# A change to a kernel

A Trainium2 kernel in raw Bass. Each change is traced through the code before it is run; then its result is given, and at the end why.

## The inputs

From the reference program:

~~~python
D_MODEL = 1024
BATCH = 1
SEQ = 512
DEPTH = 1
DEC_BATCH = 1
DEC_SEQ = 32
PAST_LEN = 128
CHUNK = 64
Q_BLOCK = 128
H_A = 8
DH_A = 64
WA = H_A * DH_A
H_B = 8
DK_B = 64
DV_B = 128
QK_B = H_B * DK_B
V_B = H_B * DV_B
CONV_W = 4
CONV_DIM = 2 * QK_B + V_B
N_GROUPS = 4
EXPERTS_PER_GROUP = 8
N_EXPERTS = N_GROUPS * EXPERTS_PER_GROUP
TOP_K = 2
D_EXPERT = 512
MOE_BLOCK = 128
EPS = 1e-6
IN_SPLITS = (WA, WA, WA, H_A, QK_B, QK_B, V_B, H_B, H_B, V_B, D_MODEL, D_MODEL)
D_IN = 3 * WA + H_A + 2 * QK_B + V_B + 2 * H_B + V_B + 2 * D_MODEL
kernel_name = "fox_gdn_hier_moe_streaming_step"
_drawn_inputs = setup_inputs
def setup_inputs(seed: int = 0) -> dict:
    key = jax.random.key(seed)
    ks = jax.random.split(key, 32)
    f32 = jnp.float32
    L = DEPTH
    def nrm(k, shape, scale):
        return jax.random.normal(k, shape, f32) * scale
    def gain(k, shape):
        return 1.0 + 0.05 * jax.random.normal(k, shape, f32)
    dt = jnp.exp(jax.random.uniform(ks[13], (L, H_B), f32, math.log(0.001), math.log(0.1)))
    return {
        "x_prompt": nrm(ks[0], (BATCH, SEQ, D_MODEL), 1.0),
        "x_sample": nrm(ks[1], (DEC_BATCH, DEC_SEQ, D_MODEL), 1.0),
        "cache_fox_k": nrm(ks[2], (L, DEC_BATCH, PAST_LEN, H_A, DH_A), 1.0),
        "cache_fox_v": nrm(ks[3], (L, DEC_BATCH, PAST_LEN, H_A, DH_A), 1.0),
        "cache_fox_logf": jax.nn.log_sigmoid(1.0 + jax.random.normal(ks[4], (L, DEC_BATCH, PAST_LEN, H_A), f32)),
        "state_gdn": nrm(ks[5], (L, DEC_BATCH, H_B, DK_B, DV_B), 0.1),
        "state_gdn_conv": nrm(ks[6], (L, DEC_BATCH, CONV_W - 1, CONV_DIM), 1.0),
        "g_mix": gain(ks[7], (L, D_MODEL)),
        "w_in": nrm(ks[8], (L, D_MODEL, D_IN), D_MODEL ** -0.5),
        "b_f": 1.0 + 0.1 * jax.random.normal(ks[9], (L, H_A), f32),
        "g_qnorm": gain(ks[10], (L, DH_A)),
        "g_knorm": gain(ks[11], (L, DH_A)),
        "w_conv": nrm(ks[12], (L, CONV_W, CONV_DIM), CONV_W ** -0.5),
        "a_log": jnp.log(jax.random.uniform(ks[14], (L, H_B), f32, 1.0, 16.0)),
        "dt_bias": dt + jnp.log(-jnp.expm1(-dt)),
        "g_onorm": gain(ks[15], (L, DV_B)),
        "b_gate": nrm(ks[16], (L, 2 * D_MODEL), 0.1),
        "w_br_a": nrm(ks[17], (L, WA, D_MODEL), WA ** -0.5),
        "w_br_b": nrm(ks[18], (L, V_B, D_MODEL), V_B ** -0.5),
        "w_out": nrm(ks[19], (L, D_MODEL, D_MODEL), D_MODEL ** -0.5),
        "g_ffn": gain(ks[20], (L, D_MODEL)),
        "w_grp": nrm(ks[21], (L, D_MODEL, N_GROUPS), D_MODEL ** -0.5),
        "b_grp": nrm(ks[22], (L, N_GROUPS), 0.01),
        "w_exp": nrm(ks[23], (L, D_MODEL, N_EXPERTS), D_MODEL ** -0.5),
        "b_exp": nrm(ks[24], (L, N_EXPERTS), 0.01),
        "w_e1": nrm(ks[25], (L, N_EXPERTS, D_MODEL, D_EXPERT), D_MODEL ** -0.5),
        "w_e3": nrm(ks[26], (L, N_EXPERTS, D_MODEL, D_EXPERT), D_MODEL ** -0.5),
        "w_e2": nrm(ks[27], (L, N_EXPERTS, D_EXPERT, D_MODEL), D_EXPERT ** -0.5),
    }
def setup_inputs(seed=0):
    import zlib
    import numpy as np
    out = dict(_drawn_inputs(seed))
    spreads = {}
    factors = {'b_grp': 2.777, 'b_exp': 4.275}
    for name, (base, spread) in spreads.items():
        noise = np.random.default_rng([zlib.crc32(name.encode()), seed]).standard_normal(out[name].shape)
        drawn = base * np.exp(spread * noise) if base else spread * noise
        out[name] = __import__('jax').numpy.asarray(drawn.astype(out[name].dtype))
    for name, factor in factors.items():
        out[name] = (out[name] * factor).astype(out[name].dtype)
    return out
~~~

## The kernel

This version passes the check below. Parts that the changes do not touch are left out, as marked.

~~~python
from contextlib import ExitStack
import concourse.bass as bass
from concourse import mybir
DT = mybir.dt
F32, F32R, I32, U32 = DT.float32, DT.float32r, DT.int32, DT.uint32
ALU = mybir.AluOpType
ACT = mybir.ActivationFunctionType
AX = mybir.AxisListType
D = 1024
KD = D // 128
NS, NP = 32, 512
NT = NS + NP
HALF = NT // 2
TILES = [(0, NS)] + [(NS + 128 * i, 128) for i in range(NP // 128)]
# ... lines 15 to 41 left out
C_GB = C_GA + D
# ... lines 43 to 47 left out
class Marks:
    def __init__(self, sem, names):
        self.sem, self.at, self.made = sem, {n: i + 1 for i, n in enumerate(names)}, 0
    def mark(self, ins, name):
        self.made += 1
        assert self.at[name] == self.made, (name, self.at[name], self.made)
# ... lines 54 to 57 left out
    def __init__(self, eng, sem, start=0):
        self.eng, self.sem, self.n = eng, sem, start
# ... lines 60 to 95 left out
    def sem(self, name, ctx=None):
        s = self.nc.alloc_semaphore(name=name)
        if ctx is None:
            self.stage_sems.append(s)
        return s
# ... lines 101 to 114 left out
def build(nc, ins, outs):
    k = Kernel(nc, ins, outs)
    k.chains = {}
    with k.top:
        for which in ("vector", "scalar"):
# ... lines 120 to 124 left out
        k.table = nc.dram_tensor("token_rows", [NT, D], F32).ap()
        k.ytok = nc.dram_tensor("choice_rows", [4 * NT, D // 2], F32).ap()
# ... lines 127 to 132 left out
        rows = k.top.enter_context(ExitStack())
        with ExitStack() as mixer:
# ... lines 135 to 141 left out
            with ExitStack() as k.stream_ctx:
# ... lines 143 to 173 left out
                k.x = k.sb("x_rows", [128, 5, D], F32, rows)
# ... lines 175 to 178 left out
def start(k):
# ... lines 180 to 197 left out
    x = k.sb("x_in", [128, 5, D], F32, k.stage)
    k.junk = k.sb("nt_sq", [128, D], F32, k.stage)
    stat = k.sb("nt_stat", [128, 3, 5], F32, k.stage)
    xn = k.sb("nt_xn", [128, 2, D], F32, k.stage)
    g_mix = k.sb("g_mix_rows", [128, D], F32, k.stage)
    junk, rt, rr = k.junk, stat[:, 1], stat[:, 2]
# ... lines 204 to 206 left out
    gain, zeroed = k.sem("nt_gain"), k.sem("nt_zeroed")
    rms = k.sem("nt_rms")
    normed = k.sem("nt_normed")
    moved = k.sem("nt_moved")
    hi_done = k.sem("nt_hi")
    lo_done = k.sem("nt_lo")
    with nc.Block() as block:
        @block.vector
        def _(v):
# ... lines 216 to 231 left out
            def normalise(t):
                c0, n = TILES[t]
                v.wait_ge(rms, t + 1)
                c(nc.vector.reciprocal(rr[0:n, t:t + 1], rt[0:n, t:t + 1]))
                if t >= 2:
                    v.wait_ge(moved, t - 1)
                nc.vector.scalar_tensor_tensor(out=xn[0:n, t % 2, :], in0=x[0:n, t, :], scalar=rr[0:n, t:t + 1],
                                               in1=g_mix[0:n, :], op0=ALU.mult, op1=ALU.mult).then_inc(normed, 1)
# ... lines 240 to 242 left out
            for t, (c0, n) in enumerate(TILES):
                if t + 2 < 5:
                    normalise(t + 2)
                for b in range(2):
                    v.wait_ge(hi_done, 2 * t + b + 1)
                    nc.vector.tensor_tensor(k.xlo[:, 4 * b:4 * b + 4, c0:c0 + n],
                                            k.bank[4 + 2 * (t % 2) + b][:, 0:4 * n].rearrange("p (k n) -> p k n", k=4),
                                            k.xhi[:, 4 * b:4 * b + 4, c0:c0 + n].bitcast(F32),
                                            ALU.subtract).then_inc(lo_done, 1)
        @block.gpsimd
        def _(g):
# ... lines 254 to 258 left out
            g.memset(k.first_stream.raw[:, 0], 0.0).then_inc(zeroed, 1)
# ... lines 260 to 278 left out
        def _(sp):
            for t, (c0, n) in enumerate(TILES):
                src = i["x_sample"][0] if t == 0 else i["x_prompt"][0, 128 * (t - 1):128 * t, :]
                sp.dma_start(x[0:n, t, :], src).then_inc(x_loaded[t], 16)
                if t == 0:
                    sp.dma_start(g_mix[:], i["g_mix"].broadcast_to([128, D])).then_inc(gain, 16)
            sp.wait_ge(zeroed, 1)
# ... lines 286 to 307 left out
        def _(a):
            c = k.chain(a, "scalar")
            a.wait_ge(early, 1)
            def squares(t):
                c0, n = TILES[t]
                a.wait_ge(x_loaded[t], 16)
                c(nc.scalar.activation(junk[0:n, :], x[0:n, t, :], ACT.Square, accum_out=stat[0:n, 0, t:t + 1]))
                nc.scalar.activation(rt[0:n, t:t + 1], stat[0:n, 0, t:t + 1], ACT.Sqrt, bias=k.eps[0:n, :],
                                     scale=1.0 / D).then_inc(rms, 1)
            def high(t):
                c0, n = TILES[t]
                a.wait_ge(moved, t + 1)
                for b in range(2):
                    nc.scalar.activation(k.xhi[:, 4 * b:4 * b + 4, c0:c0 + n],
                                         k.bank[4 + 2 * (t % 2) + b][:, 0:4 * n].rearrange("p (k n) -> p k n", k=4),
                                         ACT.Copy).then_inc(hi_done, 1)
# ... lines 324 to 334 left out
        def _(pe):
            pe.wait_ge(ints, 1)
            for t, (c0, n) in enumerate(TILES):
                pe.wait_ge(normed, t + 1)
                if t >= 2:
                    pe.wait_ge(lo_done, 2 * (t - 1))
                for d in range(KD):
                    last = nc.tensor.transpose(k.bank[4 + 2 * (t % 2) + d // 4][:, (d % 4) * n:(d % 4) * n + n],
                                               xn[0:n, t % 2, 128 * d:128 * d + 128], k.ident[0:n, 0:n])
                last.then_inc(moved, 1)
# ... lines 345 to 352 left out
    k.rows = {"x": (k.xhi, k.xlo)}
# ... lines 354 to 357 left out
class Stream:
# ... lines 359 to 374 left out
        before = sum(1 for j in range(c) if self.emptier[j] == self.emptier[c])
# ... lines 376 to 390 left out
    def split_hi(self, a, c):
# ... lines 392 to 395 left out
        self.k.nc.scalar.activation(self.whi[:, c % OPS, 0:nk, :], self.raw[:, c % RAWS, 0:nk, :], ACT.Copy)\
# ... lines 397 to 437 left out
def w_in_cols(k, c0, n=128):
    return k.i["w_in"][0].rearrange("(k p) n -> p k n", p=128)[:, :, c0:c0 + n]
def convolved_projections(k):
# ... lines 441 to 445 left out
    with ExitStack() as ctx:
# ... lines 447 to 455 left out
        logged, rows, turned, copied = (k.sem("sm_" + n) for n in ("logged", "rows", "turned", "copied"))
# ... lines 457 to 468 left out
        with nc.Block() as block:
# ... lines 470 to 492 left out
            def _(pe):
                for d in range(KD):
                    s.part(pe, 0, 1, d)
                for c in range(NCC):
                    s.product(pe, c + 1)
                    if c == 4:
                        pe.wait_ge(rows, 1)
                        for t, (c0, n) in enumerate(TILES):
                            out = k.bank[5][0:NS, 0:96] if t == 0 else k.bank[4][:, 96 * (t - 1):96 * t]
                            last = nc.tensor.transpose(out, k.sT[:, c0:c0 + n], k.ident[0:96, 0:96])
                        last.then_inc(turned, 1)
# ... lines 504 to 508 left out
            def _(a):
# ... lines 510 to 514 left out
                c_(nc.scalar.activation(k.sm_coef[64:72, :], k.sm_coef[64:72, :], ACT.Copy, scale=-1.0))
                c_(nc.scalar.activation(k.gq[:], k.gq[:], ACT.Copy, scale=DH ** -0.5))
                s.split_hi(a, LEAD)
                for c in range(NCC):
# ... lines 519 to 522 left out
                    nc.scalar.activation(cin[:, c % 2, 3:3 + NS], s.bank(c + 1, 0)[:, 0:NS], ACT.Copy)
                    nc.scalar.activation(cin[:, c % 2, 6 + NS:6 + HALF], s.bank(c + 1, 0)[:, NS:HALF], ACT.Copy)\
# ... lines 525 to 527 left out
                    nc.scalar.activation(cin[:, c % 2, 6 + HALF:6 + NT], s.bank(c + 1, 1)[:, 0:HALF], ACT.Copy)\
# ... lines 529 to 539 left out
            def _(v):
# ... lines 541 to 553 left out
                for c in range(NCC):
# ... lines 555 to 559 left out
                    if c == 5:
                        v.wait_ge(turned, 1)
# ... lines 562 to 581 left out
class Norms:
    def __init__(self, k, name, items, sq, rt, pairs):
        self.k, self.items, self.sq, self.rt, self.pairs = k, items, sq, rt, pairs
        self.nsq, self.nrt, self.npairs = sq.shape[1], rt.shape[1], len(pairs)
        self.squared, self.summed, self.logged, self.rooted, self.scaled = (
            k.sem(f"{name}_{n}") for n in ("squared", "summed", "logged", "rooted", "scaled"))
    def square(self, g, j):
        T, c = self.items[j][0:2]
# ... lines 590 to 592 left out
        self.k.nc.gpsimd.tensor_tensor(self.sq[:, j % self.nsq, :], T[:, c, :], T[:, c, :], ALU.mult).then_inc(self.squared, 1)
    def sums(self, pe, group):
        for j in group:
            pe.wait_ge(self.squared, j + 1)
# ... lines 597 to 628 left out
    def scale(self, v, group):
        for j in group:
            T, c, f = self.items[j][0:3]
            v.wait_ge(self.rooted, j + 1)
            self.k.nc.vector.scalar_tensor_tensor(out=T[:, c, :], in0=T[:, c, :], scalar=f, in1=self.rt[:, j % self.nrt, :],
                                                  op0=ALU.mult, op1=ALU.mult).then_inc(self.scaled, 1)
def delta_net(k):
# ... lines 636 to 640 left out
    tiles = lambda r: [0] * 4 if r == 0 else [1, 2, 3, 4]
    width = lambda r: NS if r == 0 else 128
    rows = lambda a: slice(64 * a, 64 * a + 64)
# ... lines 644 to 652 left out
    with ExitStack() as ctx:
# ... lines 654 to 680 left out
        sem = lambda name: k.sem("g_" + name)
# ... lines 682 to 686 left out
        zeroed, unit, blocks_in, solved, flipped, back = (sem(n) for n in ("zeroed", "unit", "blocks_in", "solved", "flipped", "back"))
# ... lines 688 to 708 left out
        before, after = lambda t: S[:, (t + 1) % 2], lambda t: S[:, t % 2]
# ... lines 710 to 716 left out
        with nc.Block() as block:
            @block.sync
            def _(sp):
# ... lines 720 to 746 left out
                for r in range(1, 5):
                    for w, made, rows_out, gone in ((0, mt_m, k.mt_rows, mt_out), (1, at_m, k.at_rows, at_out)):
                        for a in A:
                            made.wait(sp, (r, a))
# ... lines 751 to 766 left out
                sp.wait_ge(zeroed, 2)
# ... lines 768 to 791 left out
            def _(pe):
# ... lines 793 to 798 left out
                for t, (c0, n) in enumerate(TILES):
# ... lines 800 to 807 left out
                def score(r):
# ... lines 809 to 815 left out
                    for u in P4:
                        for a in A:
                            h, c = heads(r, a)[u], cols(tiles(r)[u])
# ... lines 819 to 836 left out
                    for u in P4:
                        for a in A:
                            h, c = heads(r, a)[u], cols(tiles(r)[u])
# ... lines 840 to 1028 left out
            def _(v):
# ... lines 1030 to 1053 left out
                for r in R:
                    w = width(r)
                    for a in A:
# ... lines 1057 to 1059 left out
                        for u in P4:
                            h, t, o = heads(r, a)[u], tiles(r)[u], slice(u * w, u * w + w)
# ... lines 1062 to 1132 left out
            def _(s):
                act = nc.scalar.activation
                def keep(name):
                    for c, h in fill.halves(name):
# ... lines 1137 to 1141 left out
                        act(dst, s_.bank(c, h)[:, 0:HALF], ACT.Copy if i < 4 else ACT.Silu).then_inc(s_.emptied_of(c), 1)
# ... lines 1143 to 1155 left out
                for r in R:
                    w = width(r)
                    for a in A:
# ... lines 1159 to 1161 left out
                        for u in P4:
                            h, t, o = heads(r, a)[u], tiles(r)[u], slice(u * w, u * w + w)
# ... lines 1164 to 1176 left out
                def keep_values(t, b):
                    w = width(t)
                    vT.wait(s, (t, b))
                    vgot.mark(act(vt[0:w, 512 * b:512 * b + 512], J[0:w, :], ACT.Copy), (t, b))
                def keep_inner(t):
                    w = width(t)
                    wsum.wait(s, t)
                    wgot.mark(act(inner(t)[:, :, 0:w], J[:, 0:4 * w].rearrange("p (u n) -> p u n", u=4), ACT.Copy, scale=-1.0), t)
                def keep_out(t):
                    w = width(t)
                    for a in A:
                        osum.wait(s, (t, a))
                        out.mark(act(k.yb[:, a::2, cols(t)], O[a][:, 0:4 * w].rearrange("p (u n) -> p u n", u=4), ACT.Copy),
# ... lines 1190 to 1216 left out
                for t in chunks:
                    low_m.wait(s, t)
                    lowa_c.mark(act(low[0:64], B[0][0:64, 0:256].rearrange("p (u n) -> p u n", u=8), ACT.Copy), t)
                    lowb_c.mark(act(low[64:128], B[1][64:128, 0:256].rearrange("p (u n) -> p u n", u=8), ACT.Copy), t)
# ... lines 1221 to 1223 left out
                    cross_c.mark(act(cross[64:128], B[4][64:128].rearrange("p (u n) -> p u n", u=8), ACT.Copy), t)
# ... lines 1225 to 1237 left out
            def _(g):
# ... lines 1239 to 1250 left out
                gp.memset(Xs[:], 0.0).then_inc(zeroed, 1)
                gp.memset(Xt[:], 0.0).then_inc(zeroed, 1)
# ... lines 1253 to 1333 left out
def head_rows(k):
# ... lines 1335 to 1352 left out
    with nc.Block() as block:
        @block.sync
        def _(sp):
# ... lines 1356 to 1361 left out
            for t, (c0, n) in enumerate(TILES):
# ... lines 1363 to 1380 left out
        def _(pe):
# ... lines 1382 to 1384 left out
            def turn(t, bank, src, turned, copied):
                c0, n = TILES[t]
                if t >= 2:
                    pe.wait_ge(copied, t - 1)
                for c in range(4):
                    last = nc.tensor.transpose(bank[t % 2][0:n, 128 * c:128 * c + 128], src[:, c, c0:c0 + n], k.ident[:])
                last.then_inc(turned, 1)
# ... lines 1392 to 1467 left out
        def _(a):
# ... lines 1469 to 1474 left out
            def keep_values(t):
                n = TILES[t][1]
                a.wait_ge(tv, t + 1)
                nc.scalar.activation(vt[0:n, t, :], bv[t % 2][0:n, :], ACT.Copy).then_inc(vc, 1)
            def high(h):
                a.wait_ge(gate, h + 1)
                nc.scalar.activation(k.ybh[:, h, :], k.yb[:, h, :], ACT.Copy).then_inc(hi, 1)
            c = k.chain(a, "scalar")
            c(nc.scalar.activation(k.bgate[:], k.bgate[:], ACT.Copy, scale=0.5))
# ... lines 1484 to 1506 left out
def fox_heads(k):
# ... lines 1508 to 1524 left out
    masked, bias, biasc, score, biased, probs, scaled, turned, turnedc, out, outh, outl = (
        k.sem("f_" + n) for n in ("masked", "bias", "biasc", "score", "biased", "probs", "scaled", "turned", "turnedc",
                                  "out", "outh", "outl"))
    low_heads = k.sem("f_low_heads")
    S, T, O, Z = k.bank[2:4], k.bank[4:6], k.bank[6], k.bank[7]
    sides = [(a, f) for a in A for f in (slice(0, SK), slice(SK, NK))]
    with nc.Block() as block:
        @block.gpsimd
        def _(g):
            def mask(j):
# ... lines 1535 to 1537 left out
                if 0 < t < 4:
                    g.wait_ge(biased, j)
# ... lines 1540 to 1556 left out
        def _(pe):
# ... lines 1558 to 1568 left out
            def scores(j):
                p, t = items[j]
                n, nk, blocks = sizes(t)
                c0 = TILES[t][0]
                if j >= 1:
                    pe.wait_ge(biased, j)
                for a in A:
                    b = slice(64 * a, 64 * a + 64)
                    keys = kTs[b, p, :] if t == 0 else fT[b, 4 + p, NS:NS + nk]
                    last = nc.tensor.matmul(S[a][0:n, 0:nk], fT[b, p, c0:c0 + n], keys, start=True, stop=True)
                last.then_inc(score, 1)
            def turn(j):
# ... lines 1581 to 1585 left out
                for a in A:
                    for i, (m0, mn) in enumerate(blocks):
                        last = nc.tensor.transpose(T[a][0:mn, i * n:i * n + n], pr[0:n, j % 2, a, m0:m0 + mn], k.ident[0:n, 0:n])
                last.then_inc(turned, 1)
# ... lines 1590 to 1616 left out
        def _(v):
# ... lines 1618 to 1628 left out
            def biases(j):
# ... lines 1630 to 1633 left out
                if j >= 2:
                    v.wait_ge(turned, j - 1)
# ... lines 1636 to 1641 left out
                nc.vector.tensor_scalar(st[0:n, 1, 2 * j:2 * j + 2], st[0:n, 0, 2 * j:2 * j + 2], -1.0, None, ALU.mult)\
                    .then_inc(biased, 1)
# ... lines 1644 to 1652 left out
            def low(j):
                p, t = items[j]
                c0, n = TILES[t]
                v.wait_ge(outh, j + 1)
                nc.vector.tensor_tensor(k.yal[:, p, c0:c0 + n], O[:, 0:n],
                                        k.yah[:, p, c0:c0 + n].bitcast(F32), ALU.subtract).then_inc(outl, 1)
# ... lines 1659 to 1668 left out
        def _(a):
# ... lines 1670 to 1677 left out
            def spread(p, i):
                x, f = sides[i]
                a.wait_ge(bias, 4 * p + i + 1)
                if p >= 2 and i == 0:
                    a.wait_ge(biased, 5 * (p - 1))
                nc.scalar.activation(ncb[:, p % 2, x, f], Z[:, 0:f.stop - f.start], ACT.Copy).then_inc(biasc, 1)
            def exps(j):
                p, t = items[j]
                n, nk, blocks = sizes(t)
                a.wait_ge(biased, j + 1)
# ... lines 1688 to 1692 left out
            def copy(j):
                p, t = items[j]
                n, nk, blocks = sizes(t)
                a.wait_ge(turned, j + 1)
                if j >= 1:
                    a.wait_ge(out, j)
                for x in A:
                    if t == 0:
                        nc.scalar.activation(pT[:, x, 0:n], T[x][:, 0:n], ACT.Copy)
                        last = nc.scalar.activation(pT[0:NS, x, n:2 * n], T[x][0:NS, n:2 * n], ACT.Copy)
                    else:
                        last = nc.scalar.activation(pT[:, x, 0:nk], T[x][:, 0:nk], ACT.Copy)
                last.then_inc(turnedc, 1)
            def high(j):
                p, t = items[j]
                c0, n = TILES[t]
                a.wait_ge(out, j + 1)
                nc.scalar.activation(k.yah[:, p, c0:c0 + n], O[:, 0:n], ACT.Copy).then_inc(outh, 1)
# ... lines 1711 to 1723 left out
def mixed_rows(k):
# ... lines 1725 to 1730 left out
    with nc.Block() as block:
# ... lines 1732 to 1758 left out
        def _(a):
            for c in range(KD):
# ... lines 1761 to 1771 left out
                nc.scalar.activation(mp[:, :, 0, c, :], prompt(c), ACT.Copy, scale=0.5)
                nc.scalar.activation(ms[:, 0, c, :], tmp[:, c % 2, 0:NS], ACT.Copy, scale=0.5).then_inc(high, 1)
# ... lines 1774 to 1795 left out
class OutStream:
# ... lines 1797 to 1812 left out
    def split_hi(self, a, j):
# ... lines 1814 to 1816 left out
        self.k.nc.scalar.activation(self.whi[:, j % KD, :], self.raw[:, j % KD, :], ACT.Copy).then_inc(self.hi, 1)
# ... lines 1818 to 1839 left out
ROW0 = [NP] + [128 * t for t in range(4)]
NL = 8 + NE
def expert_tensors(k):
    nc, ctx = k.nc, k.experts
    sem = lambda name: k.sem(name, ctx)
# ... lines 1845 to 1847 left out
    for s in range(2):
        k.w1.append(k.sb(f"e_w1_{s}", [128, KD, FE], F32, k.rings))
        k.w3.append(k.sb(f"e_w3_{s}", [128, KD, FE], F32, k.rings))
        k.w2.append(k.sb(f"e_w2_{s}", [128, FE // 128, D], F32, k.rings))
# ... lines 1852 to 1854 left out
    k.w2.append(k.over(f"e_w2_{s}", [128, FE // 128, D], F32, "late", 2 * size))
    k.w1.append(k.over("e_w1_3", [128, KD, FE], F32, "late", 3 * size))
    k.w3.append(k.sb("e_w3_3", [128, KD, FE], F32, k.rings, high=True))
    k.halves = k.table.rearrange("t (two n) -> (t two) n", two=2)
    k.rest, k.begun, k.front = [sem(f"rest{i}") for i in range(3)], sem("b_begun"), [sem(f"front{i}") for i in range(2)]
    k.router_loaded, k.turned, k.copied = (sem(n) for n in ("router_loaded", "b_turned", "b_copied"))
    k.idx = k.sb("slot_token", [128, NB], I32, ctx)
    k.dst = k.sb("slot_target", [128, NB], I32, ctx)
    k.eid = k.sb("more_expert", [1, MORE], I32, ctx)
    k.nmore = k.sb("more_blocks", [1, 1], I32, ctx)
    k.wt = k.sb("token_weight", [128, 5, 2], F32, ctx)
    keep = lambda name, *dims: k.sb("c_" + name, [128] + list(dims), F32, ctx)
    k.lg, k.gm, k.em8, k.rank = keep("logits", 5, NL), keep("gmax", 5, 8), keep("emax", 5, 8), keep("rank", 2, 5)
    k.oh, k.iota, k.token, k.total = keep("oh", 2, 5, NE), keep("iota", NE), keep("token", 5), keep("total", NE)
    k.slots, k.half = keep("slots", 2 * SLOTS), keep("half", 2)
    k.last_tabled, k.cleared = sem("last_tabled"), sem("b_cleared")
    k.gain = k.sb("g_ffn_runs", [128, KD], F32, ctx)
    k.xn, k.xg = keep("xn", D), k.sb("b_rows", [128, RING, D // 2], F32, ctx)
    k.first_oh = k.over("c_first_oh", [128, 5, SLOTS], F32, "b_rows")
    k.sb("b_work", [128, D], F32, ctx)
    k.xT = k.over("b_xT", [128, KD, SLOTS], F32, "b_work")
    k.hm = k.over("b_hidden", [128, FE // 2], F32, "b_work", 4 * KD * SLOTS)
    k.hT = k.over("b_hiddenT", [128, 2, 128], F32, "b_work", 4 * KD * SLOTS + 2 * FE)
    k.xn_s = [k.over("c_xn_sample0", [128, D // 2], F32, "late", 16 * KD * FE),
              k.over("c_xn_sample1", [128, D // 2], F32, "b_work", 4 * KD * SLOTS)]
    k.joined = sem("b_joined")
    k.early = lambda name, *dims, dt=F32: k.within("c_" + name, [128] + list(dims), dt, "e_w3_3", size)
    k.wr, k.br, k.gcol = k.early("w_router", KD, NL), k.early("b_router", NL), k.early("g_ffn_cols", KD)
def load_router(k, sp):
    with k.nc.allow_non_contiguous_dma(reason="router columns"):
        for dst, src in ((k.wr[:, :, 0:GROUPS], k.i["w_grp"][0].rearrange("(k p) n -> p k n", p=128)),
                         (k.wr[:, :, 8:], k.i["w_exp"][0].rearrange("(k p) n -> p k n", p=128)),
                         (k.gcol[:], k.i["g_ffn"][0].rearrange("(k p) -> p k", p=128)),
                         (k.br[:, 0:GROUPS], k.i["b_grp"].broadcast_to([128, GROUPS])),
                         (k.br[:, 8:], k.i["b_exp"].broadcast_to([128, NE])),
                         (k.gain[:], k.i["g_ffn"][0].rearrange("(p k) -> p k", k=KD))):
            sp.dma_start(dst, src).then_inc(k.router_loaded, 16)
def expert_matrix(k, name, e):
    src = k.i[name]
    return src[0, e] if isinstance(e, int) else src[0, bass.ds(e, 1)].rearrange("o r n -> (o r) n")
def load_weights(k, sp, name, tiles, loaded, e, slot):
    src = expert_matrix(k, name, e).rearrange("(p k) n -> p (k n)", p=128)
    sp.dma_start(tiles[slot][:].rearrange("p k n -> p (k n)"), src).then_inc(loaded[slot], 16)
def load_up(k, sp, e, slot):
    load_weights(k, sp, "w_e1", k.w1, k.w1_loaded, e, slot)
    load_weights(k, sp, "w_e3", k.w3, k.w3_loaded, e, slot)
def load_half(k, sp, name, tile, part, e, loaded):
    src = expert_matrix(k, name, e).rearrange("(p k) n -> p (k n)", p=128)
    half = slice(2048 * part, 2048 * part + 2048)
    sp.dma_start(tile[:].rearrange("p k n -> p (k n)")[:, half], src[:, half]).then_inc(loaded, 16)
def load_down_half(k, sp, e, slot, part, loaded):
    src = expert_matrix(k, "w_e2", e).rearrange("(a p b) n -> p a (b n)", a=2, p=128)
    sp.dma_start(k.w2[slot][:].rearrange("p (a b) n -> p a (b n)", a=2)[:, part], src[:, part]).then_inc(loaded, 16)
def load_down(k, sp, e, slot):
    src = expert_matrix(k, "w_e2", e).rearrange("(a p b) n -> p a (b n)", a=2, p=128)
    sp.dma_start(k.w2[slot][:].rearrange("p (a b) n -> p a (b n)", a=2), src).then_inc(k.w2_loaded[slot], 16)
# ... lines 1911 to 1929 stand in the diff
    def on_sync(sp):
        for j in (2 * KD - 2, 2 * KD - 1):
            o.load(sp, j)
        sp.wait_ge(padded, 2)
        load_router(k, sp)
        for e in range(2):
            load_up(k, sp, e, e)
            load_down(k, sp, e, e)
        sp.wait_ge(projected, 2)
        load_weights(k, sp, "w_e1", k.w1, k.w1_loaded, 2, 2)
        sp.wait_ge(projected, 4)
        load_weights(k, sp, "w_e3", k.w3, k.w3_loaded, 2, 2)
        sp.wait_ge(projected, 5)
        load_down(k, sp, 2, 2)
# ... lines 1944 to 1949 stand in the diff
        g.memset(k.br[:], NEG).then_inc(padded, 1)
        g.iota(iN[:], pattern=[[1, NE]], base=0, channel_multiplier=0).then_inc(made, 1)
        g.iota(sN[:].rearrange("p (a g r) -> p a g r", a=2, r=SPREAD), pattern=[[0, 2], [1, SLOTS // SPREAD], [SLOTS // SPREAD, SPREAD]],
               base=0, channel_multiplier=0).then_inc(made, 1)
        g.iota(token_i[:], pattern=[[256, 5]], base=-256 - 2 * NT, channel_multiplier=2).then_inc(made, 1)
        g.wait_ge(made, 3)
# ... lines 1956 to 1969 stand in the diff
            a.wait_ge(turned, m + 1)
            if m >= 3:
                a.wait_ge(scored, m - 2)
            nc.scalar.activation(xT[m % 3][:, :, 0:n], bank[:, 0:4 * n].rearrange("p (k n) -> p k n", k=4), ACT.Copy)\
                .then_inc(moved, 1)
        c = k.chain(a, "scalar")
        for j in (2 * KD - 2, 2 * KD - 1):
            o.split_hi(a, j)
        a.wait_ge(zeroed, 1)
        for i, t, c0, n in tiles:
            a.wait_ge(added0, i + 1)
            nc.scalar.activation(junk[0:n, :], k.x[0:n, t, 0:512], ACT.Square, accum_out=s0[0:n, t:t + 1]).then_inc(squared, 1)
            a.wait_ge(squared, i + 1)
        move(0, tiles[0][3], 0, TA)
        for s in range(1, RING):
            nc.scalar.activation(k.xg[:, s, :], k.striu[:, 0:1].broadcast_to([128, D // 2]), ACT.Copy).then_inc(k.cleared, 1)
        a.wait_ge(based, 1)
        for i, t, c0, n in tiles:
            if i >= 1:
                move(i, n, 0, TA)
            a.wait_ge(added1, i + 1)
            c(nc.scalar.activation(junk[0:n, :], k.x[0:n, t, 512:], ACT.Square, accum_out=s1[0:n, t:t + 1]))
            nc.scalar.activation(rt[0:n, t:t + 1], s1[0:n, t:t + 1], ACT.Sqrt, bias=s0[0:n, t:t + 1],
# ... lines 1993 to 2009 stand in the diff
                pe.wait_ge(added0, 5 if i == 0 else i + 1)
            else:
                pe.wait_ge(added1, i + 1)
            if i >= 1:
                pe.wait_ge(moved, 2 * i + h - 1)
            for d in range(4):
                last = nc.tensor.transpose(bank[:, d * n:d * n + n], k.x[0:n, t, 512 * h + 128 * d:512 * h + 128 * d + 128],
                                           k.ident[0:n, 0:n])
            last.then_inc(turned, 1)
        def score(i, n, h):
            pe.wait_ge(moved, 2 * i + h + 1)
            if h == 0:
                pe.wait_ge(weighed, 1)
                if i >= 2:
                    pe.wait_ge(biased, i - 1)
            for d in range(4):
                last = nc.tensor.matmul(L[i % 2][0:n, 0:NL], xT[(2 * i + h) % 3][:, d, 0:n], k.wr[:, 4 * h + d, :],
                                        start=(h == 0 and d == 0), stop=(h == 1 and d == 3))
            last.then_inc(scored, 1)
        def count(i, n):
            pe.wait_ge(chosen, i + 1)
            if i >= 1:
                pe.wait_ge(ranked, i)
                nc.tensor.matmul(C[0:n, 0:NE], k.ones[:, 0:n], run[:, i % 2, :], start=True, stop=False)
            nc.tensor.matmul(C[0:n, 0:NE], k.striu[0:n, 0:n], both[0:n, slot(i), :], start=(i == 0), stop=True).then_inc(counted, 1)
        def place(i, n):
            pe.wait_ge(ranked, i + 1)
            for j in range(2):
                at = 2 * NE * (i == 4) + NE * j
                last = nc.tensor.matmul(S[:, at:at + NE], r1[j][0:n, :], b1[0:n, j, :],
                                        start=(i in (0, 4) and j == 0), stop=(i >= 3 and j == 1))
            last.then_inc(listed, 1)
        def first_rows(i):
            t, n = tiles[i][1], tiles[i][3]
            pe.wait_ge(columns, i + 1)
            for h in range(2):
                last = nc.tensor.matmul(TA[64 * h:64 * h + 64, :], k.first_oh[0:n, t, :], k.x[0:n, t, 512 * h:512 * h + 512],
                                        start=(i == 0), stop=(i == 4))
            if i == 4:
                last.then_inc(placed, 1)
        def project(i, chunks):
            if i >= 2:
                pe.wait_ge(added1, i - 1)
            return o.second_half(pe, P[i % 2], tiles[i][1], i == 0, chunks)
        project(0, range(KD)).then_inc(projected, 1)
        for i, t, c0, n in tiles:
            turn(i, t, n, 0, TA)
            if i < 4:
                project(i + 1, range(KD // 2))
            if i >= 1:
                count(i - 1, tiles[i - 1][3])
            score(i, n, 0)
            turn(i, t, n, 1, TB)
            if i == 0:
                project(1, range(KD // 2, KD)).then_inc(projected, 1)
            if 1 <= i < 4:
                place(i - 1, tiles[i - 1][3])
# ... lines 2067 to 2069 left out
        place(3, tiles[3][3])
        first_rows(0)
        first_rows(1)
        count(4, tiles[4][3])
        pe.wait_ge(chosen, 6)
# ... lines 2075 to 2077 left out
        place(4, tiles[4][3])
    def on_vector(v):
        c = k.chain(v, "vector")
        V.memset(s0[:], 0.0).then_inc(zeroed, 1)
# ... lines 2082 to 2092 left out
        for i, t, c0, n in tiles:
            V.tensor_tensor(k.x[0:n, t, 0:512], k.x[0:n, t, 0:512], k.bank[2 + t][0:n, :], ALU.add).then_inc(added0, 1)
        v.wait_ge(made, 4)
# ... lines 2096 to 2099 left out
        V.tensor_tensor(k.wr[:], k.wr[:], k.gcol[:].unsqueeze(2).broadcast_to([128, KD, NL]), ALU.mult).then_inc(weighed, 1)
        v.wait_ge(squared, 5)
        V.tensor_scalar(s0[:], s0[:], 1.0 / D, EPS, ALU.mult, ALU.add).then_inc(based, 1)
        def ranks(i):
            t, n = tiles[i][1], tiles[i][3]
# ... lines 2105 to 2121 left out
        for i, t, c0, n in tiles:
            rows = slice(0, n)
            v.wait_ge(projected, i + 1)
            V.tensor_tensor(k.x[rows, t, 512:], k.x[rows, t, 512:], P[i % 2][rows, :], ALU.add).then_inc(added1, 1)
            if i >= 1:
                ranks(i - 1)
            v.wait_ge(rms, i + 1)
            V.reciprocal(rr[rows, t:t + 1], rt[rows, t:t + 1]).then_inc(inverted, 1)
            v.wait_ge(inverted, i + 1)
            v.wait_ge(scored, 2 * i + 2)
            V.scalar_tensor_tensor(out=k.lg[rows, t, :], in0=L[i % 2][rows, 0:NL], scalar=rr[rows, t:t + 1],
                                   in1=k.br[rows, :], op0=ALU.mult, op1=ALU.add).then_inc(biased, 1)
            v.wait_ge(biased, i + 1)
# ... lines 2135 to 2147 left out
            V.tensor_tensor(both[rows, slot(i), :], k.oh[rows, 0, t, :], k.oh[rows, 1, t, :], ALU.add).then_inc(chosen, 1)
            v.wait_ge(chosen, i + 1)
# ... lines 2150 to 2152 left out
            else:
                op.then_inc(chosen, 1)
# ... lines 2155 to 2160 left out
        v.wait_ge(placed, 1)
# ... lines 2162 to 2168 left out
def expert_blocks(k):
# ... lines 2170 to 2175 left out
    to = k.sb("b_target", [128, 1], I32, ctx)
    spare = k.sb("b_spare", [SLOTS, 4], F32, ctx)
    xg = k.xg
    xT, hm, hT = k.xT, k.hm, k.hT
    y = k.over("b_y", [128, D // 2], F32, "late", 16 * KD * FE)
    T = lambda name, *dims: k.sb("m_" + name, [128] + list(dims), F32, ctx)
    which, second, target = T("sums", 2 * NE), T("second", NE), T("target", NE)
    gd, e2, gs, wa = T("gdiff", 5, GROUPS), T("e2", 5), T("gsum", 5), T("wa", 5)
    full, ov, oi, ob = T("full", further - 1), T("over", NE), T("cum", 2, NE), T("before", NE)
    obr, q, s_ = T("obr", 10), T("q", 10), T("s", 10)
# ... lines 2186 to 2189 left out
    blk, more, tv = T("blk", 10), T("more", 10), T("tokens", 2, 5)
# ... lines 2191 to 2194 left out
    nothing = k.over("b_nothing", [128, D // 2], F32, "c_xn", 2 * D)
    ohw = T("last_weight", 2, 5)
    other = k.over("m_other", [128, 2 * SLOTS], F32, "c_xn", past)
    b1 = k.over("m_blk_oh", [128, 10, MORE], F32, "c_xn", past)
    cmpj, ejf = k.over("m_cmpj", [128, MORE, NE], F32, "c_xn"), T("ejf", MORE)
    names = ("index", "first", "up", "silu", "hidden", "hturned", "hcopied", "down", "out")
    turned, copied = k.turned, k.copied
# ... lines 2202 to 2204 left out
    blank, blanked, weighed, last_made, last_turned, last_kept, last_in, finished = (k.sem("m_" + n) for n in (
        "blank", "blanked", "weighed", "last_made", "last_turned", "last_kept", "last_in", "finished"))
# ... lines 2207 to 2210 left out
    S, M, X = k.bank[7], k.bank[6], (k.bank[0], k.bank[5])
# ... lines 2212 to 2214 left out
    def fetch(g, b, half, n, prev):
        wait(g, turned, prev + 1)
# ... lines 2217 to 2248 left out
    def products(pe, b, u, nu, d2, nd, half, m, own=False, ahead=None, halves=False):
        if own:
            turn(pe, b, half, m).then_inc(turned, 1)
        pe.wait_ge(copied, 2 * b + 1)
        wait(pe, hidden, b)
        for bank, w, loaded, made in ((1, k.w1, k.w1_loaded, first), (2, k.w3, k.w3_loaded, up)):
# ... lines 2255 to 2257 left out
            for d in range(KD):
# ... lines 2259 to 2262 left out
                for a in range(2):
                    last = nc.tensor.matmul(k.bank[bank][sl[a], 0:FH], xT[:, d, :], w[u][:, d, FH * a:FH * a + FH],
# ... lines 2265 to 2267 left out
            last.then_inc(made, 1)
        if ahead is not None:
            turn(pe, b + 1, *ahead).then_inc(turned, 1)
# ... lines 2271 to 2284 left out
    def scalar_part(a, b, u, nu, d2, nd, half, m, own=False, ahead=None, halves=False):
# ... lines 2286 to 2290 left out
        nc.scalar.activation(y[:], k.bank[4][:], ACT.Copy).then_inc(out, 1)
    def columns(v, b, a):
        if a == 0:
            v.wait_ge(turned, b + 1)
            wait(v, up, b)
        f = slice(4 * a, 4 * a + 4)
        nc.vector.tensor_tensor(xT[:, f], X[a][:, 0:4 * SLOTS].rearrange("p (k s) -> p k s", k=4),
# ... lines 2298 to 2345 left out
    yrows = k.over("y_rows", [128, 5, 2, D], F32, "late", 6 * KD * FE)
    whole = k.ytok.rearrange("(m two) n -> m (two n)", two=2)
    def load_rows(eng):
        eng.wait_ge(all_in, 1)
        for m, t in enumerate(ORDER):
            for j in range(2):
                c0, rows = NT * j + ROW0[t], TILES[t][1]
                eng.dma_start(yrows[0:rows, t, j, :], whole[c0:c0 + rows, :]).then_inc(k.got[2 * m + j], 16)
    END = [k.bank[5:7], [k.bank[7], k.bank[0]], k.bank[1:3], k.bank[3:5], k.bank[5:7]]
    def on_sync(sp):
# ... lines 2356 to 2392 left out
        for m, t in enumerate(ORDER):
            c0, rows = TILES[t]
# ... lines 2395 to 2399 left out
    def on_gpsimd(g):
        g.wait_ge(k.last_tabled, 32)
# ... lines 2402 to 2434 left out
    def on_tensor(pe):
        def beside(b):
            if b == NE - 2:
                pe.wait_ge(last_made, 1)
                for t, (c0, n) in enumerate(TILES):
# ... lines 2440 to 2451 left out
        turn_first().then_inc(turned, 1)
# ... lines 2453 to 2455 left out
        pe.wait_ge(weighed, 1)
# ... lines 2457 to 2475 left out
    def on_scalar(a):
        a.wait_ge(k.last_tabled, 32)
# ... lines 2478 to 2480 left out
        def beside(b):
            if b == NE - 2:
                a.wait_ge(last_turned, 1)
                nc.scalar.activation(last_rows[:, 1:5, :], k.bank[6][:].rearrange("p (t n) -> p t n", t=4), ACT.Copy)
                nc.scalar.activation(last_rows[:, 0, 0:NS], k.bank[7][:, 0:NS], ACT.Copy).then_inc(last_kept, 1)
                for t in ORDER[2:]:
                    n = TILES[t][1]
                    last = nc.scalar.activation(weigh[0:n, t, 0:n], k.ident[0:n, 0:n], ACT.Copy, scale=k.wt[0:n, t, 1:2])
                last.then_inc(weighed, 1)
        run_blocks(a, scalar_part, beside)
    def on_vector(v):
# ... lines 2492 to 2519 left out
            if b == 2:
                c(V.tensor_tensor(tmp[:], k.oh[:].rearrange("p j t e -> p (j t) e"),
                                  ob[:].unsqueeze(1).broadcast_to([128, 10, NE]), ALU.mult))
                c(V.tensor_reduce(obr[:], tmp[:], AX.X, ALU.add))
                c(V.tensor_tensor(cmpq[:], pairs(k.rank[:]).unsqueeze(2).broadcast_to([128, 10, further - 1]),
                                  full[:].unsqueeze(1).broadcast_to([128, 10, further - 1]), ALU.is_ge))
                c(V.tensor_reduce(q[:], cmpq[:], AX.X, ALU.add))
                c(V.scalar_tensor_tensor(out=s_[:], in0=q[:], scalar=-float(SLOTS), in1=pairs(k.rank[:]),
                                         op0=ALU.mult, op1=ALU.add))
                c(V.scalar_tensor_tensor(out=blk[:], in0=q[:], scalar=-1.0, in1=obr[:], op0=ALU.add, op1=ALU.add))
                c(V.tensor_scalar(more[:], q[:], 0.5, None, ALU.is_gt))
                c(V.tensor_tensor(tv[:], more[:].rearrange("p (j t) -> p j t", j=2),
                                  k.token[:].unsqueeze(1).broadcast_to([128, 2, 5]), ALU.mult))
            def ranked(j):
                return V.tensor_tensor(r1[:], k.slots[:].unsqueeze(1).broadcast_to([128, 5, 2 * SLOTS]),
                                       s_[:, 5 * j:5 * j + 5].unsqueeze(2).broadcast_to([128, 5, 2 * SLOTS]), ALU.is_equal)
            if b == 3:
                c(V.tensor_tensor(b1[:], k.iota[:, 0:MORE].unsqueeze(1).broadcast_to([128, 10, MORE]),
                                  blk[:].unsqueeze(2).broadcast_to([128, 10, MORE]), ALU.is_equal))
                c(V.tensor_tensor(b1[:], b1[:], pairs(tv[:]).unsqueeze(2).broadcast_to([128, 10, MORE]), ALU.mult))
                ranked(0).then_inc(coded, 1)
            if b == 5:
                v.wait_ge(listed, 1)
                ranked(1).then_inc(coded, 1)
            if b == 6:
                v.wait_ge(listed, 2)
                c(V.tensor_tensor(cmpj[:], oi[:, 1].unsqueeze(1).broadcast_to([128, MORE, NE]),
                                  k.iota[:, 0:MORE].unsqueeze(2).broadcast_to([128, MORE, NE]), ALU.is_le))
                c(V.tensor_reduce(ejf[:], cmpj[:], AX.X, ALU.add))
                c(V.tensor_copy(k.eid[:], ejf[0:1, :]))
                V.memset(nothing[:], 0.0).then_inc(blank, 1)
                c(V.tensor_copy(which[:, 0:2 * MORE], M[:, 0:2 * MORE]))
                V.scalar_tensor_tensor(out=k.idx[:, NE:], in0=which[:, 0:MORE], scalar=k.half[:, 0:1],
                                       in1=which[:, MORE:2 * MORE], op0=ALU.add, op1=ALU.add)
                c(aim(which, MORE, k.dst[:, NE:]))
                V.tensor_copy(k.nmore[:], oi[0:1, 1, NE - 1:NE]).then_inc(planned, 1)
            if b in (NE - 4, NE - 3):
                if b == NE - 4:
                    v.wait_ge(blanked, 16)
                    c(V.tensor_tensor(ohw[:], k.oh[:, :, :, NE - 1], k.wt[:].rearrange("p t j -> p j t"), ALU.mult))
                for t in range(3) if b == NE - 4 else range(3, 5):
                    V.tensor_scalar(last_oh[:, t, :], k.slots[:], k.rank[:, 0, t:t + 1], ohw[:, 0, t:t + 1],
                                    ALU.is_equal, ALU.mult)
                    c(V.tensor_scalar(other[:], k.slots[:], k.rank[:, 1, t:t + 1], ohw[:, 1, t:t + 1],
                                      ALU.is_equal, ALU.mult))
                    last = V.tensor_tensor(last_oh[:, t, :], last_oh[:, t, :], other[:], ALU.add)
                    if t < 4:
                        c(last)
                    else:
                        last.then_inc(last_made, 1)
        columns(v, 0, 0)
        columns(v, 0, 1)
        V.tensor_tensor(gd[:], k.lg[:, :, 0:GROUPS], k.gm[:, :, 0:1].broadcast_to([128, 5, GROUPS]), ALU.subtract)
        V.tensor_tensor(e2[:], k.em8[:, :, 1], k.em8[:, :, 0], ALU.subtract).then_inc(diffs, 1)
# ... lines 2574 to 2580 stand in the diff
            rows = TILES[t][1]
            v.wait_ge(k.got[2 * m + j], 16)
            if before:
                v.wait_ge(added, before)
            V.scalar_tensor_tensor(out=k.x[0:rows, t, :], in0=yrows[0:rows, t, j, :], scalar=k.wt[0:rows, t, j:j + 1],
                                   in1=k.x[0:rows, t, :], op0=ALU.mult, op1=ALU.add).then_inc(added, 1)
        def finish(m):
            t = ORDER[m]
            rows = TILES[t][1]
            v.wait_ge(last_in, m + 1)
            v.wait_ge(added, 2 * m + 2 if m < 2 else m + 3)
            for a in range(2):
                f = slice(512 * a, 512 * a + 512)
                V.tensor_tensor(k.x[0:rows, t, f], k.x[0:rows, t, f], END[m][a][0:rows, :], ALU.add).then_inc(finished, 1)
        for m in range(2):
            add_choice(m, 0, 0)
            add_choice(m, 1, 2 * m + 1)
        add_choice(2, 0, 0)
        finish(0)
        finish(1)
        add_choice(3, 0, 0)
        finish(2)
        add_choice(4, 0, 0)
        finish(3)
        finish(4)
    return on_sync, on_gpsimd, on_scalar, on_tensor, on_vector
def choices_and_experts(k):
    choices, experts = project_and_choose(k), expert_blocks(k)
    with k.nc.Block() as block:
        @block.sync
        def _(sp):
            choices[0](sp)
            experts[0](sp)
        @block.gpsimd
        def _(g):
            choices[1](g)
            experts[1](g)
        @block.scalar
        def _(a):
            choices[2](a)
            experts[2](a)
        @block.tensor
        def _(pe):
            choices[3](pe)
            experts[3](pe)
        @block.vector
        def _(v):
            choices[4](v)
            experts[4](v)
_INS = ["x_prompt", "x_sample", "cache_fox_k", "cache_fox_v", "cache_fox_logf", "state_gdn", "state_gdn_conv", "g_mix",
        "w_in", "b_f", "g_qnorm", "g_knorm", "w_conv", "a_log", "dt_bias", "g_onorm", "b_gate", "w_br_a", "w_br_b",
        "w_out", "g_ffn", "w_grp", "b_grp", "w_exp", "b_exp", "w_e1", "w_e3", "w_e2"]
_OUTS = {"y_p": (1, NP, D), "y_s": (1, NS, D)}
for _s, _n in (("p", NP), ("s", NS)):
# ... lines 2635 to 2651 left out
~~~

## The check

Each version is built for the chip and then run in the instruction-level simulator with its race detector on. The run must end, and the outputs must be finite and agree with the reference within bounds. A version can fail by a data race, a semaphore race, a deadlock, NaN or inf, wrong values, a read of memory that it has not written, or a refusal by the build. The simulator fills memory that was never written with NaN and refuses most reads of bytes that still belong to an earlier tile.

## Change 1, to the kernel above

~~~diff
--- before.py
+++ after.py
@@ -1911,19 +1911,20 @@
 def project_and_choose(k):
     nc, o = k.nc, k.out_stream
     V, T = nc.vector, k.early
-    xn, xn_s, junk, xT = k.xn, k.xn_s, k.xn_s[1], [T(f"xT{m}", 4, 128) for m in range(3)]
+    xn, xn_s, junk, xT = [k.xn, T("xn_odd", D)], k.xn_s, k.xn_s[1], [T(f"xT{m}", 4, 128) for m in range(3)]
     s0, s1, rt, rr = T("sum0", 5), T("sum1", 5), T("root", 5), T("rms", 5)
     iN, sN, token_i = T("iota_i", NE, dt=I32), T("slot_i", 2 * SLOTS, dt=I32), T("token_i", 5, dt=I32)
     gi, gf, pen, em, ei, ef = T("gidx", 8, dt=U32), T("gsel", 1), T("penalty", GROUPS), T("em", NE), T("eidx", 8, dt=U32), T("esel", 2)
     both, run, tmp = T("both", 3, NE), T("run", 2, NE), T("tmp", NE)
     r1, b1 = [T(f"rank_oh{j}", 2 * SLOTS) for j in range(2)], T("blk_oh", 2, NE)
-    made, padded, zeroed, based, weighed, added0, added1, squared, rms, tabled, turned, moved, scored, biased, chosen, \
+    made, padded, zeroed, based, weighed, added0, added1, squared, rms, turned, moved, scored, biased, chosen, \
         counted, ranked, listed, projected, columns, inverted, k.picked, k.normed = (k.sem("c_" + n) for n in (
-            "made", "padded", "zeroed", "based", "weighed", "added0", "added1", "squared", "rms", "tabled", "turned", "moved",
+            "made", "padded", "zeroed", "based", "weighed", "added0", "added1", "squared", "rms", "turned", "moved",
             "scored", "biased", "chosen", "counted", "ranked", "listed", "projected", "columns", "inverted", "picked", "normed"))
     sums = both[:, 0:2, :].rearrange("p a e -> p (a e)")
     other, scaled = T("first_other", SLOTS), T("first_scaled", 1)
-    k.tabled, placed = tabled, k.sem("c_placed")
+    k.tabled = tabled = [k.sem(f"c_tabled{j}") for j in range(2)]
+    placed = k.sem("c_placed")
     P, TA, TB, L, C, S = k.bank[0:2], k.bank[2], k.bank[3], k.bank[4:6], k.bank[6], k.bank[7]
     slot = lambda i: i % 2 if i < 4 else 2
     tiles = [(i, t, TILES[t][0], TILES[t][1]) for i, t in enumerate(ORDER)]
@@ -1944,6 +1945,7 @@
         load_weights(k, sp, "w_e1", k.w1, k.w1_loaded, 3, 3)
         sp.wait_ge(k.normed, 5)
         sp.wait_ge(k.picked, 1)
+        sp.wait_ge(tabled[1], 32)
         load_weights(k, sp, "w_e3", k.w3, k.w3_loaded, 3, 3)
     def on_gpsimd(g):
         g.memset(k.wr[:], 0.0).then_inc(padded, 1)
@@ -1956,14 +1958,11 @@
         g.iota(token_i[:, 0:1], pattern=[[0, 1]], base=2 * NP - 2 * NT, channel_multiplier=2).then_inc(made, 1)
         for j in (2 * KD - 2, 2 * KD - 1):
             o.split_lo(g, j)
-        for i, t, c0, n in tiles:
+        for i, t, c0, n in tiles[0:4]:
             g.wait_ge(k.normed, i + 1)
-            if i < 4:
-                g.dma_start(k.table[ROW0[t]:ROW0[t] + n, :], xn[0:n, :]).then_inc(tabled, 16)
-            else:
-                for h in range(2):
-                    g.dma_start(k.table[ROW0[t]:ROW0[t] + n, 512 * h:512 * h + 512], xn_s[h][0:n, :]).then_inc(k.last_tabled, 16)
-        g.wait_ge(tabled, 64)
+            g.dma_start(k.table[ROW0[t]:ROW0[t] + n, :], xn[i % 2][0:n, :]).then_inc(tabled[i % 2], 16)
+        for j in range(2):
+            g.wait_ge(tabled[j], 32)
     def on_scalar(a):
         def move(i, n, h, bank):
             m = 2 * i + h
@@ -1993,17 +1992,20 @@
                                  scale=1.0 / D).then_inc(rms, 1)
             move(i, n, 1, TB)
             a.wait_ge(inverted, i + 1)
-            if 1 <= i < 4:
-                a.wait_ge(tabled, 16 * i)
+            if 2 <= i < 4:
+                a.wait_ge(tabled[i % 2], 16)
             rows = k.x[0:n, t, :].rearrange("n (p k) -> n p k", k=KD)
             if i < 4:
-                nc.scalar.activation(xn[0:n, :].rearrange("n (k p) -> n p k", k=KD), rows, ACT.Copy,
+                nc.scalar.activation(xn[i % 2][0:n, :].rearrange("n (k p) -> n p k", k=KD), rows, ACT.Copy,
                                      scale=rr[0:n, t:t + 1]).then_inc(k.normed, 1)
             else:
                 for h in range(2):
                     last = nc.scalar.activation(xn_s[h][0:n, :].rearrange("n (k p) -> n p k", k=4), rows[:, :, 4 * h:4 * h + 4],
                                                 ACT.Copy, scale=rr[0:n, t:t + 1])
                 last.then_inc(k.normed, 1)
+                a.wait_ge(k.normed, 5)
+                for h in range(2):
+                    a.dma_start(k.table[ROW0[t]:ROW0[t] + n, 512 * h:512 * h + 512], xn_s[h][0:n, :]).then_inc(k.last_tabled, 16)
     def on_tensor(pe):
         def turn(i, t, n, h, bank):
             if h == 0:
@@ -2574,7 +2576,8 @@
         c(V.tensor_copy(which[:], S[:, 0:2 * NE]))
         c(V.tensor_tensor(which[:], which[:], S[:, 2 * NE:4 * NE], ALU.add))
         aim(which, NE, k.dst[:, 0:NE]).then_inc(targets, 1)
-        v.wait_ge(k.tabled, 64)
+        for j in range(2):
+            v.wait_ge(k.tabled[j], 32)
         run_blocks(v, vector_part, beside)
         def add_choice(m, j, before):
             t = ORDER[m]
~~~

### Trace

1. Hunks in order.
 - `xn` becomes a list of `k.xn` and a new `T("xn_odd", D)`, carved by `k.early` inside `e_w3_3`. The one semaphore `tabled` becomes `c_tabled0` and `c_tabled1`, kept as `k.tabled`.
 - Sync gains `sp.wait_ge(tabled[1], 32)` ahead of the last `w_e3` load into slot 3.
 - GpSimd loops over `tiles[0:4]`, alternates buffers and semaphores, and waits 32 on each. Its two sample-tile DMAs go.
 - Scalar waits `tabled[i % 2]` at 16 for i = 2, 3, writes `xn[i % 2]`, and at i = 4 waits `normed` 5 and issues the two sample DMAs on `k.last_tabled`.
 - Vector waits 32 on each of `k.tabled`.

2. Space for `xn_odd`. `e_w3_3` is [128, 8, 512] F32, 16384 bytes per partition. SLOTS is 64, from `TA[64 * h:64 * h + 64, :]` as the output of `k.first_oh`; NE is 32, NL is 40.
 - `wr` 1280, `br` 160, `gcol` 32: 1472.
 - Three `xT` of 2048: 7616.
 - `s0`, `s1`, `rt`, `rr` of 20: 7696.
 - `iN` 128, `sN` 512, `token_i` 20: 8356.
 - `gi` 32, `gf` 4, `pen` 16, `em` 128, `ei` 32, `esel` 8: 8576.
 - `both` 384, `run` 256, `tmp` 128: 9344.
 - `r1` 1024, `b1` 256: 10624. `other` 256, `scaled` 4: 10884.
 - `xn_odd` 4096: 14980.
 That leaves 1404 bytes. Rounding each of the small tensors up to 32 bytes adds under 200. The definition of `within` is left out, and so is any further early tensor; on the printed ones it fits.

3. Are the bytes of `xn_odd` written before the first read? For i = 1 the scalar activation writes `xn[1][0:n, :]` through a permuted view "n (k p) -> n p k", covering 1024 elements on n = 128 partitions. The DMA then reads `xn[1][0:128, :]` after `g.wait_ge(k.normed, 2)`. Every byte read has been written. The first write has no wait in front of it. Is someone else using those bytes at that time? The only other names in `e_w3_3` are its carved neighbours and the weight tile itself, whose load comes in step 5. That write meets no other access.

4. Walking tiles on scalar and GpSimd.
 - i = 0: scalar writes `xn[0]`, `normed` = 1; GpSimd issues DMA 0, adding 16 to `tabled[0]`.
 - i = 1: scalar skips the wait and writes `xn[1]`, `normed` = 2; DMA 1 adds to `tabled[1]`.
 - i = 2: `a.wait_ge(tabled[0], 16)`. Only DMA 0 can have been issued on that semaphore, since DMA 2 needs `normed` 3, which this very write produces. So 16 means DMA 0 in full. Overwriting `xn[0]` is safe.
 - i = 3: `tabled[1]` at 16 likewise means DMA 1 alone, because DMA 3 needs `normed` 4.
 The Trainium skill, on DMA, warns that two DMAs in flight on one semaphore can fill each other's count; here the second on each semaphore follows the first's full 16. The split actually removes the mixed count that a single semaphore would have given with two buffers. At the end both reach 32, which matches every final wait.

5. Can the weight load into `e_w3_3` overwrite `xn_odd` while DMA 3 is reading? The load is behind `k.normed` 5, `k.picked` 1 and now `tabled[1]` 32. `normed` 5 covers the scalar writes; `tabled[1]` 32 covers both reads of `xn_odd`. `k.xn` lies outside that tile, so `tabled[0]` is not required there. `load_up` and the earlier loads touch slots 0 to 2 and `w1` slot 3 in "late". The added wait closes this one.

6. The sample tile at i = 4. Scalar writes `xn_s[0]` and `xn_s[1]`; the second carries the `normed` increment. The skill's PSUM page gives ScalarE a strict FIFO queue, and `a.wait_ge(k.normed, 5)` holds the queue until the second has completed. `normed` is incremented only by scalar's own activations: four plus this one is 5. So the DMA trigger cannot run ahead of the data. Without that wait, issue order alone would have been insufficient.
 Legality: F32 SBUF to F32 DRAM, no cast, no accumulate, 32 partitions of 512 contiguous values. The skill allows a plain DMA from ACT.

7. `k.last_tabled` users. Two DMAs of 16 give 32, and the waits are `g.wait_ge(k.last_tabled, 32)` and `a.wait_ge(k.last_tabled, 32)`, both full totals. GpSimd no longer waits `normed` 5 itself, but `last_tabled` 32 can only arrive after the scalar passed that value, and it opens the GpSimd expert part. So the fetches from the table follow all writes: four DMAs by `tabled[0]` and `tabled[1]` at 32, and the sample halves by `last_tabled`.

8. Reuse of the sample buffers. `y` shares "late" at `16 * KD * FE` with `xn_s[0]`; scalar writes it in `scalar_part`, after its own `last_tabled` wait. `xn_s[1]` spans bytes 2048 to 4096 of `b_work`, where `hm` and `hT` lie. Their writing lines are left out; the printed order `silu` then `hidden` hangs on scalar, past that wait. `xT`, written by vector in `columns` earlier, ends at byte 4 * 8 * 64 = 2048, so no overlap. The final value and moment of this semaphore are what the consumers need, whichever queue raises it.

9. Reuse of `c_xn`: `nothing`, `m_other`, `b1`, `cmpj` are written in vector's `beside`, inside `run_blocks`, after vector waits both `k.tabled` at 32. All reads of `k.xn` (DMAs 0 and 2) are finished. Nothing printed still compares `k.tabled` as a single semaphore; the left-out lines cannot be checked.

10. Deadlock? Scalar i = 2 needs DMA 0, which needs `normed` 1, already raised. Scalar i = 3 needs DMA 1, needing `normed` 2. Sync needs DMA 3, needing `normed` 4. GpSimd finishes its four without the sample tile, then needs `last_tabled`, which scalar issues before it enters its expert part; scalar's `inverted` waits come from vector, whose wait on `tabled` comes only after its choice loop. No cycle. Semaphore use rises by one; the total in force is not printed.

11. Weighing. The riskiest new access is DMA 3's read of `xn_odd` against the `w_e3` load over the same bytes, closed by `sp.wait_ge(tabled[1], 32)`. Next is the scalar-issued sample DMA, closed by `a.wait_ge(k.normed, 5)`. No fault was found; the remaining risk lies in unseen carvings of `e_w3_3` and unseen uses of `tabled`. The forecast is a pass with values unchanged.

Verdict before the run: it passes the check (chance of passing: 88 in 100).

### Result

The version passed the check.

## Why change 1 passed

A near version failed with a semaphore race:

~~~text
SemaphoreRace: Activation (I-9056) waits for semaphore $172 c_tabled >= 16, which can be met by Pool (I-8683) (incremented it to 16) and also by Pool (I-8685) (incremented it to 32): on hardware the wait may pass after either.
~~~

From that version to this one:

~~~diff
--- before.py
+++ after.py
@@ -1918,11 +1918,12 @@
     both, run, tmp = T("both", 3, NE), T("run", 2, NE), T("tmp", NE)
     r1, b1 = [T(f"rank_oh{j}", 2 * SLOTS) for j in range(2)], T("blk_oh", 2, NE)
-    made, padded, zeroed, based, weighed, added0, added1, squared, rms, tabled, turned, moved, scored, biased, chosen, \
+    made, padded, zeroed, based, weighed, added0, added1, squared, rms, turned, moved, scored, biased, chosen, \
         counted, ranked, listed, projected, columns, inverted, k.picked, k.normed = (k.sem("c_" + n) for n in (
-            "made", "padded", "zeroed", "based", "weighed", "added0", "added1", "squared", "rms", "tabled", "turned", "moved",
+            "made", "padded", "zeroed", "based", "weighed", "added0", "added1", "squared", "rms", "turned", "moved",
             "scored", "biased", "chosen", "counted", "ranked", "listed", "projected", "columns", "inverted", "picked", "normed"))
     sums = both[:, 0:2, :].rearrange("p a e -> p (a e)")
     other, scaled = T("first_other", SLOTS), T("first_scaled", 1)
-    k.tabled, placed = tabled, k.sem("c_placed")
+    k.tabled = tabled = [k.sem(f"c_tabled{j}") for j in range(2)]
+    placed = k.sem("c_placed")
     P, TA, TB, L, C, S = k.bank[0:2], k.bank[2], k.bank[3], k.bank[4:6], k.bank[6], k.bank[7]
     slot = lambda i: i % 2 if i < 4 else 2
@@ -1945,5 +1946,5 @@
         sp.wait_ge(k.normed, 5)
         sp.wait_ge(k.picked, 1)
-        sp.wait_ge(tabled, 16 * 4)
+        sp.wait_ge(tabled[1], 32)
         load_weights(k, sp, "w_e3", k.w3, k.w3_loaded, 3, 3)
     def on_gpsimd(g):
@@ -1960,6 +1961,7 @@
         for i, t, c0, n in tiles[0:4]:
             g.wait_ge(k.normed, i + 1)
-            g.dma_start(k.table[ROW0[t]:ROW0[t] + n, :], xn[i % 2][0:n, :]).then_inc(tabled, 16)
-        g.wait_ge(tabled, 64)
+            g.dma_start(k.table[ROW0[t]:ROW0[t] + n, :], xn[i % 2][0:n, :]).then_inc(tabled[i % 2], 16)
+        for j in range(2):
+            g.wait_ge(tabled[j], 32)
     def on_scalar(a):
         def move(i, n, h, bank):
@@ -1992,5 +1994,5 @@
             a.wait_ge(inverted, i + 1)
             if 2 <= i < 4:
-                a.wait_ge(tabled, 16 * (i - 1))
+                a.wait_ge(tabled[i % 2], 16)
             rows = k.x[0:n, t, :].rearrange("n (p k) -> n p k", k=KD)
             if i < 4:
@@ -2575,5 +2577,6 @@
         c(V.tensor_tensor(which[:], which[:], S[:, 2 * NE:4 * NE], ALU.add))
         aim(which, NE, k.dst[:, 0:NE]).then_inc(targets, 1)
-        v.wait_ge(k.tabled, 64)
+        for j in range(2):
+            v.wait_ge(k.tabled[j], 32)
         run_blocks(v, vector_part, beside)
         def add_choice(m, j, before):
~~~

The weakest place is the scalar wait before `xn[0]` is written again at i = 2. With two buffers, scalar reaches i = 1 without waiting for any table DMA, so the DMAs of tiles 0 and 1 can be in flight together.

In the near version both did `.then_inc(tabled, 16)`, and scalar waited `a.wait_ge(tabled, 16 * (i - 1))`, which is 16 at i = 2. The message reports that wait as one that Pool I-8683 (to 16) or Pool I-8685 (to 32) can meet; by the code these are likely the DMAs of tiles 0 and 1. The Trainium skill's DMA page gives the rule: DMAs in flight on one semaphore can fill each other's count, so each in-flight slot needs its own.

The passing version has `.then_inc(tabled[i % 2], 16)` and `a.wait_ge(tabled[i % 2], 16)`. On `tabled[0]` the DMA of tile 2 cannot add before `normed` 3, which the guarded write itself raises; `tabled[1]` holds the same way with tile 3 and `normed` 4.

The kernel before the change was protected by its single buffer: `a.wait_ge(tabled, 16 * i)` at i = 1 came before the write that releases the second DMA.

On a chip. No chip run of this version is shown, and a pass in the simulator leaves that open.

The trace in hindsight. The forecast was right. Step 4 decided it: one outstanding DMA per semaphore, each released by the write that the wait guards. Step 5 closes the other real risk, the `w_e3` load over `xn_odd`, with `sp.wait_ge(tabled[1], 32)`.

Step 3 is false in "The first write has no wait in front of it": at i = 1 `a.wait_ge(inverted, i + 1)` stands before it, with value 2; only a `tabled` wait is absent. The recount of step 2 agrees: 14980 bytes, 1404 left.

Steps 2, 3, 8 and 9 rested partly on left-out lines. The pass settles for the simulator the doubts over space, unseen users of those bytes and unseen uses of `k.tabled`.

To carry over. When a staging buffer that feeds DMAs is doubled, check whether two of those DMAs can now be in flight on one semaphore under a wait for less than the full total; one semaphore per buffer keeps the count unambiguous if the next DMA on it is released only after the wait or after the increments that the wait counts.
